# A change to a kernel

A Trainium2 kernel in Tile. Each change is traced through the code before it is run; then its result is given, and at the end why.

## The inputs

From the reference program:

~~~python
D_MODEL = 1024
BATCH = 1
SEQ = 256
DEPTH = 2
CHUNK = 64
Q_BLOCK = 128
NORM_EPS = 1e-6
RWKV_HEADS = 8
RWKV_HEAD_DIM = 64
RWKV_WIDTH = RWKV_HEADS * RWKV_HEAD_DIM
DECAY_LORA = 64
ICLR_LORA = 64
GATE_LORA = 128
DECAY_SCALE = math.exp(-0.5)
LNX_EPS = 64e-5
MLA_HEADS = 8
Q_LORA = 384
KV_LORA = 256
QK_NOPE = 64
QK_ROPE = 32
V_HEAD = 64
ROPE_THETA = 10000.0
D_FF = 2816
N_EXPERTS = 8
TOP_K = 2
D_FF_EXPERT = 3584
N_DENSE = (DEPTH + 1) // 2
N_MOE = DEPTH // 2
SHIFT_SIZES = (RWKV_WIDTH, RWKV_WIDTH, RWKV_WIDTH, DECAY_LORA, ICLR_LORA, GATE_LORA)
REST_SIZES = (Q_LORA, KV_LORA, QK_ROPE, D_MODEL, D_MODEL)
SHIFT_WIDTH = sum(SHIFT_SIZES)
IN_WIDTH = SHIFT_WIDTH + sum(REST_SIZES)
kernel_name = 'hybrid_rwkv7_mla_moe_adaln_block'
~~~

The reference program's inputs, by name, type and shape:

~~~text
x: float32 [1, 256, 1024]
c: float32 [1, 1024]
positions: int32 [1, 256]
ada_w: float32 [2, 2, 1024, 3072]
ada_b: float32 [2, 2, 3072]
norm_mix: float32 [2, 1024]
norm_ffn: float32 [2, 1024]
norm_final: float32 [1024]
w_in: float32 [2, 1024, 4512]
tshift_mu: float32 [2, 1792]
w0: float32 [2, 512]
w_up: float32 [2, 64, 512]
a0: float32 [2, 512]
a_up: float32 [2, 64, 512]
g_up: float32 [2, 128, 512]
k_k: float32 [2, 512]
k_a: float32 [2, 512]
r_k: float32 [2, 8, 64]
lnx_g: float32 [2, 512]
lnx_b: float32 [2, 512]
rwkv_out: float32 [2, 512, 1024]
q_norm: float32 [2, 384]
w_qb: float32 [2, 384, 768]
kv_norm: float32 [2, 256]
w_kvb: float32 [2, 256, 1024]
mla_out: float32 [2, 512, 1024]
w_o: float32 [2, 1024, 1024]
ffn_w1: float32 [1, 1024, 2816]
ffn_w3: float32 [1, 1024, 2816]
ffn_w2: float32 [1, 2816, 1024]
router_w: float32 [1, 1024, 8]
router_b: float32 [1, 8]
moe_w1: float32 [1, 8, 1024, 3584]
moe_w3: float32 [1, 8, 1024, 3584]
moe_w2: float32 [1, 8, 3584, 1024]
~~~

## The kernel

This version passes the check below. Parts that the changes do not touch are left out, as marked.

~~~python
import math
from contextlib import ExitStack
import numpy as np
import concourse.bass as bass
import concourse.tile as tile
from concourse import mybir
from concourse._compat import with_exitstack
import concourse._compat as _compat
def _warn_once_fixed(msg, *args, **kwargs):
    kwargs.pop("level", None)
_compat.warn_once_per_call_stack = _warn_once_fixed
_compat.log.warn_once_per_call_stack = _warn_once_fixed
# ... lines 13 to 21 left out
OP = mybir.AluOpType
# ... lines 23 to 25 left out
D = 1024
T = 256
KB = D // 128
RW = 512
NE = 8
DFF = 2816
DFE = 3584
EPS = 1e-6
LNX_EPS = 64e-5
DECAY_SCALE = math.exp(-0.5)
QK_SCALE = 96 ** -0.5
CAP = 128
def _consts():
# ... lines 39 to 60 left out
    late = {}
# ... lines 62 to 74 left out
(CST, _off0), (CST2, _off1) = _consts()
# ... lines 76 to 91 left out
PRM_OFF["norm_final"] = (_o, 8)
# ... lines 93 to 95 left out
def _pack_params(inp):
    cols = np.empty((128, NPRM), np.float32)
    def put(key, v):
        o, w = PRM_OFF[key]
        cols[:, o:o + w] = np.asarray(v).reshape(w, 128).T
    for l in range(2):
        for n, _ in _PRM:
            put((n, l), inp[n][l])
        for s in range(2):
            put(("ada_b", l, s), inp["ada_b"][l, s])
    put("norm_final", inp["norm_final"])
# ... lines 107 to 116 stand in the diff
        r = len(self.tiles)
        self.tiles.append([ap, n, None])
        for o in range(0, n, piece):
            self.units.append([key, r, o, min(piece, n - o), rep, whole, None])
        return -(-n // piece)
    def load(self, upto):
        while self.loaded < min(upto, len(self.tiles)):
            t = self.tiles[self.loaded]
            k = self.loaded - self.bufs
# ... lines 126 to 132 stand in the diff
            self.k.nc.sync.dma_start(dst, t[0])
            t[2] = raw
            self.loaded += 1
    def used(self, u):
        if u + 1 == len(self.units) or self.units[u + 1][1] > self.units[u][1]:
            r, b, m = self.units[u][1], self.bufs, len(self.more)
            self.load(r + 1 + b + m if r < b else max(2 * b + m, r + 1 + b))
    def splits(self, upto):
        nc = self.k.nc
        while self.split < min(upto, len(self.units)):
            u = self.units[self.split]
            _, r, o, n, rep, whole, _ = u
            self.load(r + 1)
            if not whole:
                src = self.tiles[r][2][:, o:o + n]
                hi = self.ppool.tile([128, self.piece], F32R, name=self.name + "h", tag=self.name + "h", bufs=self.pbufs)
                lo = self.ppool.tile([128, self.piece], F32R, name=self.name + "l", tag=self.name + "l", bufs=self.pbufs)
                if rep:
                    n *= 4
                    src = src.rearrange("p (a b) -> p a b", b=rep).unsqueeze(2).to_broadcast([128, n // (4 * rep), 4, rep])
                    self.k.split(hi[:, :n].rearrange("p (a r b) -> p a r b", r=4, b=rep),
                                 lo[:, :n].rearrange("p (a r b) -> p a r b", r=4, b=rep), src)
# ... lines 155 to 183 left out
class K:
    def __init__(self, ctx, tc, I, out, dbg):
        self.ctx, self.tc, self.nc, self.I, self.out = ctx, tc, tc.nc, I, out
        self.dbg = dbg or {}
    def c(self, name):
        i, o, w = CST_OFF[name]
        return (self.cst2 if i else self.cst)[:, o:o + w]
    def p(self, *key):
        o, w = PRM_OFF[key if len(key) > 1 else key[0]]
        return self.prm[:, o:o + w]
# ... lines 194 to 196 left out
    def split(self, hi, lo, src):
        self.nc.scalar.activation(hi, src, AF.Copy)
        self.nc.vector.tensor_sub(lo, src, hi.bitcast(F32))
# ... lines 200 to 204 left out
    def rsqrt(self, src, n, eps, scale=1.0):
# ... lines 206 to 210 left out
        v.tensor_scalar(m, src, scale, eps, op0=OP.mult, op1=OP.add)
# ... lines 212 to 214 left out
        for _ in range(3):
# ... lines 216 to 219 left out
    def pg(self, name):
        return self.psg.tile([128, 512], F32, name=name, tag="pg")
# ... lines 222 to 232 left out
        ps = self.pg("ada")
# ... lines 234 to 255 left out
    def ada_aside(self, l, s, ch):
        eng = self.nc.gpsimd if ADA_POOL else self.nc.vector
        mod = self.mods[l, s]
        acc = self.ws.pool.tile([128, 512], F32, name="adaT", tag="adaT", bufs=1)
        for t in range(4):
            rv = self.ws.take(("ada", l, s, ch), 2)
# ... lines 262 to 267 left out
            self.ws.taken()
            if t < 3:
                yield 0.0
        def end():
            pc = self.pc("adac")
            for q in range(4):
                self.nc.tensor.matmul(pc[:, q:q + 1], acc[:, q * 128:q * 128 + 128], self.c("one"),
                                      start=q == 0, stop=q == 3, skip_group_check=True)
            self.nc.vector.tensor_add(mod[:, ch * 4:ch * 4 + 4], pc[:, :4],
                                      self.p("ada_b", l, s)[:, ch * 4:ch * 4 + 4])
# ... lines 278 to 286 stand in the diff
            self.sums = self.pg("rms")
        sv = self.sums[:, :4].rearrange("p (a b) -> p a b", a=2)
        v, act = nc.vector, nc.scalar
        if kb == 0:
            self.sq = self.work.tile([128, T], F32, name="sqs", tag="sqs", bufs=1)
            act.activation(self.sq, self.xT[:, kb, :], AF.Square)
            return
        if sq is None:
            sq = self.work.tile([128, T], F32, name="sq", tag="sq", bufs=3)
        act.activation(sq, self.xT[:, kb, :], AF.Square)
        if kb < KB - direct:
            v.tensor_add(self.sq, self.sq, sq)
            if kb < KB - direct - 1:
                return
            sq = self.sq
        def end():
            for tt in range(2):
                nc.tensor.matmul(sv[:, tt, :], sq[:, tt * 128:tt * 128 + 128], self.c("c1024"),
                                 start=kb < KB - direct and tt == 0, stop=kb == KB - 1, skip_group_check=True)
        self.later.append(end)
    def scale(self):
        self.late()
        sv = self.sums[:, :4].rearrange("p (a b) -> p a b", a=2)
        self.sums = None
# ... lines 311 to 314 left out
        for tt in range(2):
# ... lines 316 to 318 left out
    def modulated(self, mod, gname, l, rb, kbs, h):
# ... lines 320 to 325 left out
        for kb in kbs:
            u = self.work.tile([128, T], F32, name="hu", tag="sq", bufs=3)
            hi, lo = h[0][kb], h[1][kb]
# ... lines 329 to 338 left out
        for _ in gen:
# ... lines 340 to 342 left out
    def plan(self, key, ap, nkb, ncol, piece=512):
# ... lines 344 to 349 left out
        ps = ps.rearrange("p (a t) -> p a t", a=2)
# ... lines 351 to 361 left out
    def setup(self):
        nc, ctx, tc, I = self.nc, self.ctx, self.tc, self.I
        self.keep = ctx.enter_context(tc.tile_pool(name="keep", bufs=1))
        self.small = ctx.enter_context(tc.tile_pool(name="small", bufs=2))
        self.work = ctx.enter_context(tc.tile_pool(name="work", bufs=2))
        self.psg = ctx.enter_context(tc.tile_pool(name="psg", bufs=2, space=PSUM))
        self.dram = ctx.enter_context(tc.tile_pool(name="dram", bufs=2, space=DRAM))
        self.mods, self.later, self.sums = {}, [], None
        self.prm = self.keep.tile([128, NPRM], F32, name="prm")
        nc.sync.dma_start(self.prm, I["prm"])
        self.xT = self.keep.tile([128, KB, T], F32, name="xT")
        self.cst = self.keep.tile([128, CST.shape[1]], F32, name="cst")
        pos = self.keep.tile([128, 2], I32, name="pos")
# ... lines 375 to 381 left out
        with tc.tile_pool(name="angle", bufs=1, side="right") as w:
# ... lines 383 to 388 left out
        for tt in range(2):
# ... lines 390 to 411 left out
    def mix_plan(self, l):
        I, w = self.I, self.I["w_in"][l]
# ... lines 414 to 469 left out
    def mix(self, l, order):
        nc, tc = self.nc, self.tc
        with ExitStack() as st:
# ... lines 473 to 475 left out
            self.rp = st.enter_context(tc.tile_pool(name=f"rp{l}", bufs=1, reuse_waits="tile"))
            self.pc = self.pr_
            self.sta = ExitStack()
            self.ra = self.sta.enter_context(tc.tile_pool(name=f"ra{l}", bufs=1, reuse_waits="tile"))
# ... lines 480 to 483 left out
            now, need = 0.0, None
            while dense or chains:
                ready = [c for c in chains if c[1] is None or c[1] in self.done]
                first = min(ready, key=lambda c: c[0], default=None)
# ... lines 488 to 510 left out
    def dense(self, l, st, order):
        nc, tc, I = self.nc, self.tc, self.I
# ... lines 513 to 527 left out
            def f(ps):
                if c == 0:
                    self.pk, self.ksq = self.e4("pk"), self.e4("ksq")
                for b in range(2):
                    j = 2 * c + b
                    shifted(self.pk[:, j, :], ps[:, b, :], 4 + j)
                    act.activation(self.ksq[:, j, :], self.pk[:, j, :], AF.Square, scale=self.p("k_k", l)[:, j:j + 1])
                if c:
                    self.done.add("k")
            return f
        def ev_r(c):
            def f(ps):
                if c == 0:
                    self.pr = self.e4("pr")
                for b in range(2):
                    shifted(self.pr[:, 2 * c + b, :], ps[:, b, :], 2 * c + b)
                if c:
                    self.done.add("r")
            return f
        def ev_v(c):
            def f(ps):
                if c == 0:
                    self.pv = self.rp.tile([128, 4, T], F32, name="pv")
                for b in range(2):
                    shifted(self.pv[:, 2 * c + b, :], ps[:, b, :], 8 + 2 * c + b)
                if c:
                    self.done.add("v")
            return f
        def onto(c):
            mod = self.mods[l, 0]
            def f(ps):
                if c == 0:
                    hg = self.hg = self.small.tile([128, 8], F32, name="hg", tag="hg")
                    v.tensor_scalar(hg, mod[:, 16:24], 0.5, None, op0=OP.mult)
                for b in range(2):
                    kb = 2 * c + b
                    v.scalar_tensor_tensor(self.xT[:, kb, :], ps[:, b, :], self.hg[:, kb:kb + 1], self.xT[:, kb, :],
                                           op0=OP.mult, op1=OP.add)
                    self.square(kb)
                if l == 1:
                    self.route(c)
# ... lines 569 to 571 left out
            def f(ps):
                t = gates[x, c] = gp[0].tile([128, 2, T], F32, name="g" + x, tag="g" + x, bufs=4)
                act.activation(t, ps, AF.Tanh, scale=0.5)
            return f
        def gated(x, c):
            def f(ps):
                g = gates[x, c]
                v.scalar_tensor_tensor(g, g, 1.0, ps, op0=OP.add, op1=OP.mult)
                if c not in merged:
                    merged[c] = g
                    return
                v.tensor_add(g, g, merged[c])
                if not mhl[0]:
                    self.halves(mhl)
                for b in range(2):
                    self.split(mhl[0][2 * c + b], mhl[1][2 * c + b], g[:, b, :])
            return f
        def make(n):
# ... lines 590 to 601 left out
            if n in ("ka", "qa0", "qa1", "kr"):
                if not lr:
                    lr.append(ExitStack())
                    self.lr = lr[0].enter_context(tc.tile_pool(name=f"lr{l}", bufs=1, side="right", reuse_waits="tile"))
# ... lines 606 to 620 left out
        for n, units in order:
            if n == "!scale":
                rs = self.scale()
            elif n == "!spread":
                rb = self.spread(rs)
# ... lines 626 to 629 left out
            elif n == "!kr":
                rs = self.rsqrt(self.ssv[:, :, :, 0], 4, EPS)
# ... lines 632 to 634 left out
            elif n == "!mp":
                yield "beside"
                self.mp = st.enter_context(tc.tile_pool(name=f"mp{l}", bufs=1, reuse_waits="tile"))
                self.done.add("mp")
            elif n == "!gates":
# ... lines 640 to 642 left out
                gp.append(gst.enter_context(tc.tile_pool(name=f"gp{l}", bufs=1, side="right", reuse_waits="tile")))
# ... lines 644 to 671 left out
    def rwkv(self, l):
        nc, I = self.nc, self.I
        v, act, pe = nc.vector, nc.scalar, nc.tensor
        ra, rp, e4 = self.ra, self.rp, self.e4
        ident = self.c("ident")
        def flat(t):
# ... lines 678 to 703 left out
        for tt in range(2):
# ... lines 705 to 735 left out
        pk, sq = self.pk, self.ksq
        ps = self.pr_("hn")
        sv = ps[:, :16].rearrange("p (a h) -> p a h", a=2)
        b8 = self.c("bones8").rearrange("p (j h) -> p j h", j=4)
        for tt in range(2):
# ... lines 741 to 743 left out
        rs = self.rsqrt(ps[:, :16], 16, 1e-12).rearrange("p (a h) -> p a h", a=2)
# ... lines 745 to 750 left out
        kk = e4("kk")
# ... lines 752 to 768 left out
        v.scalar_tensor_tensor(ta, ta, 1.0, kk, op0=OP.add, op1=OP.mult)
# ... lines 770 to 835 left out
        ps = self.pr_("Y0")
# ... lines 837 to 851 left out
        ps = self.pr_("M0")
# ... lines 853 to 859 left out
        ps = self.pr_("Y1")
# ... lines 861 to 868 left out
        ps = self.pr_("T21")
# ... lines 870 to 886 left out
        for tt in range(2):
# ... lines 888 to 945 left out
            rs = self.rsqrt(yss, 8, LNX_EPS, 1.0 / 64)
# ... lines 947 to 962 left out
    def beside(self, l):
# ... lines 964 to 967 left out
        ident, pv, sg = self.c("ident"), self.pv, self.sg
        def flat(t):
            return t.rearrange("p j t -> p (j t)")
        act.activation(sg, sg, AF.Tanh, scale=0.5)
# ... lines 972 to 1013 left out
    def lowrank(self, l, n, his, los):
# ... lines 1015 to 1027 left out
        def f(ps):
            g = self.p(gname, l)
            for b in range(b0, b0 + nb):
                x = ps[:, b - b0, :]
                sq = self.work.tile([128, T], F32, name="msq", tag="sq", bufs=3)
                act.activation(sq, x, AF.Square)
                act.activation(dst[:, 0, b, :], x, AF.Copy, scale=g[:, b:b + 1])
                v.scalar_tensor_tensor(dst[:, 1, b, :], x, g[:, b:b + 1], dst[:, 0, b, :].bitcast(F32),
                                       op0=OP.mult, op1=OP.subtract)
                def end(b=b, sq=sq):
                    for tt in range(2):
                        pe.matmul(self.ssv[:, w, tt, :], sq[:, tt * 128:tt * 128 + 128], self.c(cn),
                                  start=n == "ka" and b == 0 and tt == 0, stop=b == last, skip_group_check=True)
                self.later.append(end)
        return self.proj((l, n), his, los, f, **(dict(ncol=128, per=4) if n == "qa1" else {}))
    def keys(self, l, ch):
        nc, mp, rs = self.nc, self.mp, self.rsk
# ... lines 1045 to 1048 left out
        ps = [self.pj_("kv") for _ in range(2)]
        for kb in range(2):
# ... lines 1051 to 1055 left out
            if kb:
                for tt in range(2):
                    p4 = ps[tt].rearrange("p (h d) -> p h d", h=4)
                    nc.scalar.activation(self.k4[:, tt, ch * 4:ch * 4 + 4, 0:64], p4[:, :, 0:64], AF.Copy,
                                         scale=rs[:, 2 + tt:3 + tt])
# ... lines 1061 to 1063 left out
    def queries(self, l, ch):
        if ch == 0:
            self.q = self.mp.tile([128, 2, 768], F32, name="q")
        ps = self.pj_("pj").rearrange("p (a t) -> p a t", a=2)
        for kb in range(3):
# ... lines 1069 to 1073 left out
            if kb == 2:
                for tt in range(2):
                    self.nc.scalar.activation(self.q[:, tt, ch * 256:(ch + 1) * 256], ps[:, tt, :], AF.Copy,
                                              scale=self.rsk[:, tt:tt + 1])
            yield 6 * MM
    def attend(self, l):
        nc, I = self.nc, self.I
        v, act, pe = nc.vector, nc.scalar, nc.tensor
        ident = self.c("ident")
        yield "mp"
        mp, kr = self.mp, self.kr
        ps = self.pa_("krT")
        for tt in range(2):
# ... lines 1087 to 1111 left out
        es, eTs, qk = {}, {}, {}
# ... lines 1113 to 1116 left out
        def turn(hp):
            out = []
            for src, n in ((k4, "kT"), (q4, "qT")):
                ps = self.pa_("qkT")
                for a in range(2):
                    for tt in range(2):
                        pe.transpose(ps[0:96, (a * 2 + tt) * 128:(a * 2 + tt + 1) * 128], src[:, tt, hp * 2 + a, :], ident)
                dst = both[n][hp % 2]
                dv = dst[0:96].rearrange("p a t -> p (a t)")
                if n == "qT":
                    act.activation(dv, ps[0:96], AF.Copy)
                else:
                    v.tensor_copy(dv, ps[0:96])
                out.append(dst)
            qk[hp] = out
        def scores(hp, tt):
# ... lines 1133 to 1141 left out
            rs = self.small.tile([128, 2], F32, name="rsum", tag="rsum")
# ... lines 1143 to 1148 left out
        def turned(hp, tt):
            nt = tt + 1
            pt = self.pa_("pT")
            for a in range(2):
                for kt in range(nt):
                    i = a * nt + kt
                    pe.transpose(pt[:, i * 128:i * 128 + 128], es[hp, tt][:, a, kt * 128:kt * 128 + 128], ident)
            eT = eTs[hp, tt] = mp.tile([128, 4, 128], F32, name="eT", tag="eT", bufs=2)
            act.activation(eT[:, :2 * nt, :].rearrange("p i q -> p (i q)"), pt[:, :256 * nt], AF.Copy)
# ... lines 1158 to 1184 left out
    def ffn_plan(self):
        I = self.I
        nfb = DFF // 128
        def ada(tiles):
            for key, ap, n, kw in tiles:
                self.ws.add(key, ap, n, **kw)
        ada(self.ada_plan(0, 1, 4))
        steps = [t for x in AFTER for t in self.ada_plan(*x)]
        for fb in range(nfb + 1):
            for w in ("ffn_w1", "ffn_w3", "ffn_w2"):
                if w == "ffn_w2":
                    if fb:
                        self.ws.add((w, fb - 1), I[w][(fb - 1) * 128:fb * 128, :], 1024, 512)
                elif fb < nfb:
                    self.ws.add((w, fb), I[w][fb], 1024, 512)
                if self.ffn_step(fb, w):
                    ada([steps.pop(0)])
    def ffn_step(self, fb, w):
        return 2 <= fb < 16 and w != "ffn_w2"
    def ffn(self):
        nc, tc = self.nc, self.tc
# ... lines 1206 to 1217 stand in the diff
            fp = st.enter_context(tc.tile_pool(name="fp", bufs=2))
            acc = [psa.tile([128, 2, T], F32, name=f"acc{i}") for i in range(4)]
            self.pc = lambda name: psh.tile([128, 2, T], F32, name="psh")[:, 0, :]
            for i, _ in enumerate(self.aside(self.ada(0, 1, 4))):
                if i == 1:
                    rs = self.scale()
            rb = self.spread(rs)
            his, los = h = [], []
            for _ in self.modulated(mod, "norm_ffn", 0, rb, range(KB), h):
                pass
            behind = None
            ada = self.aside(x for a in AFTER for x in self.ada(*a))
            for fb in range(nfb + 1):
                if fb < nfb:
                    ps = psh.tile([128, 2, T], F32, name="psh")
                    for i, w in enumerate(("ffn_w1", "ffn_w3")):
                        for k0 in (0, 4):
                            whi, wlo = self.ws.take((w, fb), 4)
                            for k in range(4):
                                kb = k0 + k
                                self.mm3(ps[:, i, :], whi[:, k, :], wlo[:, k, :], his[kb], los[kb],
                                         start=kb == 0 and i == 0, stop=kb == KB - 1)
                        if self.ffn_step(fb, w):
                            next(ada)
                if behind:
                    ahi, alo = behind
                    for b0 in (0, 4):
                        whi, wlo = self.ws.take(("ffn_w2", fb - 1), 4)
# ... lines 1246 to 1249 left out
                if fb < nfb:
# ... lines 1251 to 1256 left out
                    self.split(ahi, alo, a)
                    behind = ahi, alo
            self.late()
            for kb in range(KB):
                v.scalar_tensor_tensor(self.xT[:, kb, :], acc[kb // 2][:, kb % 2, :], mod[:, 16 + kb:17 + kb],
                                       self.xT[:, kb, :], op0=OP.mult, op1=OP.add)
                self.square(kb)
        self.dump("x2_0", self.xT)
    def route_begin(self, st, l):
        nc, tc = self.nc, self.tc
        mod = self.mods[l, 1]
# ... lines 1268 to 1274 stand in the diff
        nc.vector.scalar_tensor_tensor(self.gs, mod[:, 8:16], 1.0, self.p("norm_ffn", l), op0=OP.add, op1=OP.mult)
        self.sb = pool.tile([128, 8], F32, name="sb")
        ps = self.pg("sb")[:, :8]
        for kb in range(KB):
            nc.tensor.matmul(ps, mod[:, kb:kb + 1].to_broadcast([128, 128]), rw[:, kb, :], start=kb == 0, stop=kb == KB - 1)
        nc.vector.tensor_add(self.sb, ps, rb)
        self.lT = self.pr_("lgT")[0:8, :T]
    def route(self, c):
        v, act, pe = self.nc.vector, self.nc.scalar, self.nc.tensor
        x = [self.xg.tile([128, 2, T], F32R, name=f"xg{i}", tag=f"xg{i}") for i in range(2)]
        for b in range(2):
            kb = 2 * c + b
            act.activation(x[0][:, b, :], self.xT[:, kb, :], AF.Copy, scale=self.gs[:, kb:kb + 1])
            v.scalar_tensor_tensor(x[1][:, b, :], self.xT[:, kb, :], self.gs[:, kb:kb + 1], x[0][:, b, :].bitcast(F32),
                                   op0=OP.mult, op1=OP.subtract)
        def logits():
            for b in range(2):
                kb = 2 * c + b
                for i in range(4):
                    pe.matmul(self.lT, self.rs2[i // 2][:, kb, :], x[i % 2][:, b, :], start=kb == 0 and i == 0,
                              stop=kb == KB - 1 and i == 3)
        def turn():
            for i in range(2):
                pt = self.pa_("xgT").rearrange("p (t b d) -> p t b d", t=2, b=2)
                for tt in range(2):
                    for b in range(2):
                        pe.transpose(pt[:, tt, b, :], x[i][:, b, tt * 128:tt * 128 + 128].bitcast(F32), self.c("ident"))
                dst = self.ht[i][:, :, c * 256:c * 256 + 256].rearrange("p t (b d) -> p t b d", b=2)
                if i and c < 3:
                    v.tensor_copy(dst, pt)
                else:
                    act.activation(dst, pt, AF.Copy)
        self.later += [logits, turn]
    def route_end(self):
        self.lgT = self.work.tile([128, T], F32, name="lgT", tag="sq", bufs=3)[0:8]
        self.nc.scalar.activation(self.lgT, self.lT, AF.Copy)
    def moe(self, l):
        nc, tc, I = self.nc, self.tc, self.I
# ... lines 1313 to 1323 stand in the diff
        lv = ps[:, :16].rearrange("p (a e) -> p a e", a=2)
        for tt in range(2):
            pe.transpose(lv[:, tt, :], self.lgT[:, tt * 128:tt * 128 + 128], self.c("ident")[0:8, 0:8])
        rs = self.scale()
        self.rs = [mk.tile([128, 2], F32R, name=f"rs{i}") for i in range(2)]
        def t28(name):
            return mk.tile([128, 2, 8], F32, name=name)
        def t21(name):
            return mk.tile([128, 2, 1], F32, name=name)
        lg, w, rank, ind = t28("lg"), t28("lw"), t28("rank"), t28("ind")
        for tt in range(2):
            v.scalar_tensor_tensor(lg[:, tt, :], lv[:, tt, :], rs[:, tt:tt + 1], self.sb, op0=OP.mult, op1=OP.add)
        self.split(*self.rs, rs)
        self.dump("lg", lg)
        cmp, eq = (self.work.tile([128, T], F32, name=n, tag="sq", bufs=3)[:, :128]
                   .rearrange("p (a b c) -> p a b c", a=2, b=8) for n in ("cmp", "eq"))
        mine, other = (x.to_broadcast([128, 2, 8, 8]) for x in (lg.unsqueeze(3), lg.unsqueeze(2)))
        v.tensor_tensor(eq, other, mine, op=OP.is_equal)
        v.tensor_tensor(cmp, other, mine, op=OP.is_gt)
        v.tensor_mul(eq, eq, self.c("first").rearrange("p (a b) -> p a b", a=8).unsqueeze(1).to_broadcast([128, 2, 8, 8]))
        v.tensor_add(cmp, cmp, eq)
        v.tensor_reduce(rank, cmp, axis=AX.X, op=OP.add)
        v.tensor_scalar(ind, rank, 2.0, None, op0=OP.is_lt)
        ps = self.pg("pos")
# ... lines 1348 to 1350 left out
        pos = t28("place")
        v.tensor_copy(pos.rearrange("p a e -> p (a e)"), ps[:, :16])
        comb = t28("comb")
        mxc = mk.tile([1, 1], I32, name="mxc")
        def weights():
            d, p1, p2 = t21("d"), t21("p1"), t21("p2")
            ohs, ms = [], []
            for r in range(2):
                m, oh = t21(f"m{r}"), t28(f"oh{r}")
                v.tensor_scalar(oh, rank, float(r), None, op0=OP.is_equal)
                v.tensor_mul(w, oh, lg)
                v.tensor_reduce(m, w, axis=AX.X, op=OP.add)
                ohs.append(oh)
                ms.append(m)
# ... lines 1365 to 1369 left out
            v.tensor_mul(comb, ohs[0], p1.to_broadcast([128, 2, 8]))
            v.tensor_mul(w, ohs[1], p2.to_broadcast([128, 2, 8]))
            v.tensor_add(comb, comb, w)
            self.dump("comb", comb)
            over = mk.tile([1, 8], F32, name="over")
            ps = self.pg("cnt")
            pe.matmul(ps[0:32, 0:8], self.c("ones")[:, 0:32], ind[:, 0, :], start=True, stop=False)
# ... lines 1377 to 1446 stand in the diff
                e, f = x
                for w in ("moe_w1", "moe_w3"):
                    for k0 in (0, 4):
                        ws.add((w, e, f), I[w][e, k0 * 128:k0 * 128 + 512, f * 512:f * 512 + 512]
                               .rearrange("(k p) n -> p k n", p=128), 2048)
            if y:
                e, f = y
                for k0 in (0, 2):
                    r = f * 512 + k0 * 128
                    ap = I["moe_w2"][e, r:r + 256, :]
                    if y == seq[-1]:
# ... lines 1458 to 1464 stand in the diff
        def up(e, f, hg, wsl, behind):
            i = e % 2
            hps = []
            for w in ("moe_w1", "moe_w3"):
                if behind and w == "moe_w3":
                    behind[2] = turned(behind[2])
                ps = self.pshh.tile([128, 512], F32, name="ph", tag="p" + w)
                for k0 in range(0, 8, 2):
# ... lines 1473 to 1478 stand in the diff
                                 start=kb == 0, stop=kb == 7)
                hps.append(ps)
            a = self.ex.tile([128, 512], F32, name="ea", tag="ea", bufs=1)
            act.activation(a, hps[0], AF.Silu)
            v.scalar_tensor_tensor(a, a, wsl[:, i:i + 1], hps[1], op0=OP.mult, op1=OP.mult)
            return a
        def turned(a):
            pt = self.pg("aT")
            for k in range(4):
                pe.transpose(pt[:, k * 128:k * 128 + 128], a[:, k * 128:k * 128 + 128], self.c("ident"))
            ahi = self.ex.tile([128, 512], F32R, name="eahi", tag="eahi", bufs=1)
            alo = self.ex.tile([128, 512], F32R, name="ealo", tag="ealo", bufs=1)
            self.split(ahi, alo, pt)
            return ahi, alo
        def down(e, f, aT, py, selT, then=None):
            ahi, alo = aT
            ends, last = f == nf - 1, e == NE - 1 and f == nf - 1
            for p in range(4):
                whi, wlo = ws.take(("moe_w2", e, f), 2)
                for j in range(2):
                    c, kk = (p // 2, p % 2 * 2 + j) if last else (j, p)
# ... lines 1500 to 1542 stand in the diff
                a = up(e, f, hg, wsl, behind)
                now = [e, f, a, py, selT]
                if behind:
# ... lines 1546 to 1572 stand in the diff
        self.hx = self.ctx.enter_context(tc.tile_pool(name="hx", bufs=1, side="right"))
        with ExitStack() as st:
            wp = st.enter_context(tc.tile_pool(name="wp", bufs=2))
            self.ws = Stream(self, wp, "w", 1024, 5, 512, 4, 3)
            orders = [self.mix_plan(0)]
            self.ffn_plan()
            orders.append(self.mix_plan(1))
            sq = [], []
            self.halves(sq)
            for kb in range(KB):
                self.square(kb, sq[1][kb].bitcast(F32), 0)
# ... lines 1584 to 1592 left out
def tile_kernel(ctx: ExitStack, tc: tile.TileContext, I, out, dbg=None, stop=None):
    K(ctx, tc, I, out, dbg).run(stop)
def tiled(w, n):
    L, kk, nn = w.shape
    return np.ascontiguousarray(w.reshape(L, kk // 128, 128, nn // n, n).transpose(0, 3, 2, 1, 4)).reshape(
        L, nn // n, 128, kk // 128 * n)
def layout(inputs):
# ... lines 1600 to 1602 left out
    first = [1536, 512, 768, 0, 256, 1024, 1280, 2176, 1792]
# ... lines 1604 to 1634 left out
def kernel(**inputs):
# ... lines 1636 to 1639 left out
    I = {k: nc.dram_tensor(f"in_{k}_dram", a.shape, mybir.dt.from_np(a.dtype), kind="ExternalInput").ap()
# ... lines 1641 to 1646 left out
~~~

## The check

Each version is built for the chip and then run in the instruction-level simulator with its race detector on. The run must end, and the outputs must be finite and agree with the reference within bounds. A version can fail by a data race, a semaphore race, a deadlock, NaN or inf, wrong values, a read of memory that it has not written, or a refusal by the build. The simulator fills memory that was never written with NaN and refuses most reads of bytes that still belong to an earlier tile. Tile gives a tile its slot at its first write; tiles of one tag take their slots in the order in which the code first writes them, while other ready work may be reordered; a deadlock over slots is found when the kernel is built.

## Change 1, to the kernel above

~~~diff
--- before.py
+++ after.py
@@ -107,10 +107,10 @@
     put("c", inp["c"][0])
     return cols
 class Stream:
-    def __init__(self, k, pool, name, raw, bufs, piece, pbufs, ahead, ppool=None, more=()):
+    def __init__(self, k, pool, name, raw, bufs, piece, pbufs, ahead, ppool=None, more=(), slots=0):
         self.k, self.pool, self.ppool, self.name = k, pool, ppool or pool, name
         self.raw, self.bufs, self.piece, self.pbufs, self.ahead = raw, bufs, piece, pbufs, ahead
-        self.more = more
+        self.more, self.slots = more, slots
         self.tiles, self.units, self.loaded, self.split, self.pos = [], [], 0, 0, 0
     def add(self, key, ap, n, piece=None, rep=None, whole=False):
         piece = n if whole else piece or self.piece
@@ -126,7 +126,7 @@
             if 0 <= k < len(self.more):
                 raw = self.more[k]()
             else:
-                raw = self.pool.tile([128, self.raw], F32, name=self.name + "r", tag=self.name + "r", bufs=self.bufs)
+                raw = self.pool.tile([128, self.raw], F32, name=self.name + "r", tag=self.name + "r", bufs=max(self.bufs, self.slots))
             dst = raw[:, :t[1]]
             if len(t[0].shape) == 3:
                 dst = dst.rearrange("p (a b) -> p a b", a=t[0].shape[1])
@@ -278,9 +278,9 @@
         self.later.append(end)
         yield 0.4
     def late(self, n=None):
-        for f in self.later[:n]:
+        now, self.later = self.later[:n], self.later[n:] if n is not None else []
+        for f in now:
             f()
-        del self.later[:n]
     def square(self, kb, sq=None, direct=2):
         nc = self.nc
         if kb == 0 and self.sums is None:
@@ -1206,12 +1206,6 @@
         v, act = nc.vector, nc.scalar
         mod = self.mods[0, 1]
         nfb = DFF // 128
-        I = self.I
-        self.cst2 = self.keep.tile([128, CST2.shape[1]], F32, name="cst2")
-        nc.gpsimd.dma_start(self.cst2, I["cst2"])
-        self.router = self.keep.tile([128, 8, 8], F32, name="rw"), self.keep.tile([128, 8], F32, name="rb")
-        nc.gpsimd.dma_start(self.router[0], I["router_w"].rearrange("(k p) e -> p k e", p=128))
-        nc.gpsimd.dma_start(self.router[1], I["router_b"].partition_broadcast(128))
         with ExitStack() as st:
             psa = st.enter_context(tc.tile_pool(name="psacc", bufs=1, space=PSUM))
             psh = st.enter_context(tc.tile_pool(name="psh", bufs=2, space=PSUM))
@@ -1268,7 +1262,11 @@
         pool = self.ctx.enter_context(tc.tile_pool(name="ht", bufs=1, side="right", reuse_waits="tile"))
         self.xg = st.enter_context(tc.tile_pool(name="xg", bufs=1, side="right", reuse_waits="tile"))
         self.ht = [pool.tile([128, 2, D], F32R, name=f"ht{i}") for i in range(2)]
-        rw, rb = self.router
+        self.cst2 = pool.tile([128, CST2.shape[1]], F32, name="cst2")
+        rw, rb = pool.tile([128, 8, 8], F32, name="rw"), pool.tile([128, 8], F32, name="rb")
+        nc.sync.dma_start(rw, self.I["router_w"].rearrange("(k p) e -> p k e", p=128))
+        nc.sync.dma_start(rb, self.I["router_b"].partition_broadcast(128))
+        nc.sync.dma_start(self.cst2, self.I["cst2"])
         self.rs2 = [self.xg.tile([128, 8, 8], F32R, name=f"rw{i}") for i in range(2)]
         self.split(*self.rs2, rw)
         self.gs = pool.tile([128, 8], F32, name="gs1")
@@ -1313,11 +1311,11 @@
         v, act, pe = nc.vector, nc.scalar, nc.tensor
         mod = self.mods[l, 1]
         st = self.ctx
-        mk, ex, ef, es, eq = (st.enter_context(tc.tile_pool(name=n, bufs=1, reuse_waits="tile"))
-                              for n in ("mk", "ex", "ef", "es", "eq"))
+        ef, ex, eq, es, mk = (st.enter_context(tc.tile_pool(name=n, bufs=1, reuse_waits="tile"))
+                              for n in ("ef", "ex", "eq", "es", "mk"))
         self.ex, self.es, self.eq = ex, es, eq
         self.ef = lambda tag: ef.tile([128, 2 * D], F32R, name=tag, tag=tag)
-        ws = self.expert_stream([lambda tag=tag: self.ef(tag).bitcast(F32) for tag in ("hg0", "hg1", "ey")])
+        ws = self.expert_stream(10, [lambda tag=tag: self.ef(tag).bitcast(F32) for tag in ("hg0", "hg1", "ey")])
         ws.load(ws.bufs + len(ws.more))
         ws.splits(4)
         ps = self.pg("lg")
@@ -1377,70 +1375,82 @@
             pe.matmul(ps[0:32, 0:8], self.c("ones")[:, 0:32], ind[:, 1, :], start=False, stop=True)
             v.tensor_copy(over, ps[0:1, 0:8])
             v.tensor_reduce(mxc, over, axis=AX.X, op=OP.max)
-        self.later.append(weights)
+        self.todo, self.pending = [], [weights]
         self.comb, self.ind, self.pos, self.gate2, self.shift2 = comb, ind, pos, mod[:, 16:24], mod[:, 0:8]
         with ExitStack() as s2:
             self.pshh = s2.enter_context(tc.tile_pool(name="pshh", bufs=2, space=PSUM))
             self.psy = s2.enter_context(tc.tile_pool(name="psy", bufs=1, space=PSUM))
-            self.experts(self.c("slots"), ws)
+            self.experts(ws)
             cnt = nc.values_load(mxc, min_val=0, max_val=256)
             with tc.If(cnt > CAP):
-                slots2 = mk.tile([128, 128], F32, name="slots2")
-                v.tensor_scalar(slots2, self.c("slots"), float(CAP), None, op0=OP.add)
-                self.experts(slots2, self.expert_stream(), self.sums)
+                self.pos = t28("place2")
+                v.tensor_scalar(self.pos, pos, float(-CAP), None, op0=OP.add)
+                self.experts(self.expert_stream(8), False)
             self.final()
-    def tokens(self, e0, slots, first=False):
+    def tokens(self, e0, first=False):
         nc = self.nc
         v, act, pe = nc.vector, nc.scalar, nc.tensor
         ident = self.c("ident")
         sel = self.ex.tile([128, 2, 2, 128], F32R, name="sel", tag="sel")
         selT = self.ex.tile([128, 2, T], F32R, name="selT", tag="selT", bufs=2)
         wsl = self.ex.tile([128, 2], F32, name="wsl", tag="wsl", bufs=2)
-        for i in range(2):
-            e = e0 + i
-            for tt in range(2):
-                v.tensor_scalar(sel[:, tt, i, :], slots, self.pos[:, tt, e:e + 1], self.ind[:, tt, e:e + 1],
-                                op0=OP.is_equal, op1=OP.mult)
-        ps = self.pg("rsS")[:, :T]
-        for n in range(4):
-            pe.matmul(ps, self.rs[n // 2][:, n % 2:n % 2 + 1].to_broadcast([128, 128]), sel[:, n % 2].rearrange("p e s -> p (e s)"),
-                      start=n == 0, stop=n == 3)
         rss = self.ex.tile([128, T], F32, name="rss", tag="rss")
-        v.tensor_copy(rss, ps)
         if e0 // 2 % 2:
             hg = [self.ef(f"hg{i}") for i in range(2)]
         else:
             hg = [self.hx.tile([128, KB, T], F32R, name=n, tag=n).rearrange("p k t -> p (k t)") for n in ("hhi", "hlo")]
         hg = [x.rearrange("p (k e s) -> p k e s", k=KB, e=2) for x in hg]
-        for kq in range(4):
-            ps = self.psy.tile([128, 512], F32, name="py0", tag=f"py{kq // 2}") if kq % 2 and first else self.pg("hg")
-            for k in range(2):
-                kb = 2 * kq + k
-                pk, shift = ps[:, k * T:k * T + T], self.shift2[:, kb:kb + 1]
-                for n in range(4):
-                    pe.matmul(pk, self.ht[n // 2][:, n % 2, kb * 128:kb * 128 + 128], sel[:, n % 2].rearrange("p e s -> p (e s)"),
-                              start=k == 0 and n == 0, stop=n == 3, skip_group_check=True)
-                hi, lo = (x[:, kb].rearrange("p e s -> p (e s)") for x in hg)
-                u = self.work.tile([128, T], F32, name="su", tag="sq", bufs=3)
-                v.tensor_mul(u, pk, rss)
-                act.activation(hi, u, AF.Identity, bias=shift, scale=1.0)
-                v.scalar_tensor_tensor(lo, u, shift, hi.bitcast(F32), op0=OP.add, op1=OP.subtract)
-        def back():
-            for i in range(2):
+        flat = [sel[:, tt].rearrange("p e s -> p (e s)") for tt in range(2)]
+        def find(i):
+            for tt in range(2):
                 e = e0 + i
-                ps = self.pg("selT")
-                for tt in range(2):
-                    pe.transpose(ps[:, tt * 128:tt * 128 + 128], sel[:, tt, i, :].bitcast(F32), ident)
-                v.tensor_copy(selT[:, i, :], ps[:, :T])
-                ps = self.pg("wsl")
-                for tt in range(2):
-                    pe.matmul(ps[:, 0:8], sel[:, tt, i, :].bitcast(F32), self.comb[:, tt, :], start=tt == 0, stop=tt == 1)
-                v.tensor_copy(wsl[:, i:i + 1], ps[:, e:e + 1])
-        self.later.append(back)
+                v.tensor_scalar(sel[:, tt, i, :], self.c("slots"), self.pos[:, tt, e:e + 1], self.ind[:, tt, e:e + 1],
+                                op0=OP.is_equal, op1=OP.mult)
+        def norm():
+            ps = self.pg("rsS")[:, :T]
+            for n in range(4):
+                pe.matmul(ps, self.rs[n // 2][:, n % 2:n % 2 + 1].to_broadcast([128, 128]), flat[n % 2], start=n == 0, stop=n == 3)
+            if first:
+                v.tensor_copy(rss, ps)
+            else:
+                act.activation(rss, ps, AF.Copy)
+        pk = [None]
+        def gather(kb):
+            if kb % 2 == 0:
+                pk[0] = self.psy.tile([128, 512], F32, name="py0", tag=f"py{kb // 4}") if kb // 2 % 2 and first else self.pg("hg")
+            ps, shift = pk[0][:, kb % 2 * T:kb % 2 * T + T], self.shift2[:, kb:kb + 1]
+            for n in range(4):
+                pe.matmul(ps, self.ht[n // 2][:, n % 2, kb * 128:kb * 128 + 128], flat[n % 2],
+                          start=kb % 2 == 0 and n == 0, stop=n == 3, skip_group_check=True)
+            hi, lo = (x[:, kb].rearrange("p e s -> p (e s)") for x in hg)
+            u = self.work.tile([128, T], F32, name="su", tag="sq", bufs=3)
+            v.tensor_mul(u, ps, rss)
+            act.activation(hi, u, AF.Identity, bias=shift, scale=1.0)
+            v.scalar_tensor_tensor(lo, u, shift, hi.bitcast(F32), op0=OP.add, op1=OP.subtract)
+        def back(i):
+            e = e0 + i
+            ps = self.pg("selT")
+            for tt in range(2):
+                pe.transpose(ps[:, tt * 128:tt * 128 + 128], sel[:, tt, i, :].bitcast(F32), ident)
+            act.activation(selT[:, i, :], ps[:, :T], AF.Copy)
+            ps = self.pg("wsl")
+            for tt in range(2):
+                pe.matmul(ps[:, 0:8], sel[:, tt, i, :].bitcast(F32), self.comb[:, tt, :], start=tt == 0, stop=tt == 1)
+            v.tensor_copy(wsl[:, i:i + 1], ps[:, e:e + 1])
+        self.todo += [lambda i=i: find(i) for i in range(2)] + [norm]
+        self.todo += [lambda kb=kb: gather(kb) for kb in range(KB)]
+        if first:
+            self.step(len(self.todo))
+        self.todo += self.pending + [lambda i=i: back(i) for i in range(2)]
+        self.pending = []
         return hg, selT, wsl
-    def expert_stream(self, more=()):
+    def step(self, n=1):
+        for f in self.todo[:n]:
+            f()
+        del self.todo[:n]
+    def expert_stream(self, bufs=10, more=()):
         I, nf = self.I, DFE // 512
-        ws = Stream(self, self.es, "e", 2048, 10, 1024, 4, 3, self.eq, more)
+        ws = Stream(self, self.es, "e", 2048, bufs, 1024, 4, 3, self.eq, more, 10)
         seq = [(e, f) for e in range(NE) for f in range(nf)]
         for x, y in zip(seq + [None], [None] + seq):
             if x:
@@ -1458,7 +1468,7 @@
                         ap = I["moe_w2"][e, f * 512:f * 512 + 512, k0 * 256:k0 * 256 + 512]
                     ws.add(("moe_w2", e, f), ap.rearrange("(k p) n -> p k n", p=128), 2048)
         return ws
-    def experts(self, slots, ws, sums=None):
+    def experts(self, ws, first=True):
         nc, tc, I = self.nc, self.tc, self.I
         v, act, pe = nc.vector, nc.scalar, nc.tensor
         nf = DFE // 512
@@ -1473,6 +1483,7 @@
                     whi, wlo = ws.take((w, e, f), 2)
                     if k0 == 4:
                         self.late()
+                    self.step()
                     for k in range(2):
                         kb = k0 + k
                         self.mm3(ps, hg[0][:, kb, i, :], hg[1][:, kb, i, :], whi[:, k, :], wlo[:, k, :],
@@ -1500,43 +1511,48 @@
                     self.mm3(py[c], ahi[:, kk * 128:kk * 128 + 128], alo[:, kk * 128:kk * 128 + 128],
                              whi[:, j, :], wlo[:, j, :], start=f == 0 and kk == 0, stop=ends and kk == 3)
                 if then and p == 0:
-                    then[2] = turned(then[2])
+                    with tc.high_priority(200):
+                        then[2] = turned(then[2])
                 if ends and p == 1:
                     y = self.ef("ey").rearrange("p (i c n) -> p i c n", i=2, c=2)
                 if last and p == 1:
                     self.split(y[:, 0, 0, :], y[:, 1, 0, :], py[0])
                 if last and p == 2:
                     back(e, 0, y, selT)
+                    back(e, 2, y, selT)
             if last:
                 self.split(y[:, 0, 1, :], y[:, 1, 1, :], py[1])
-                back(e, 1, y, selT)
+                back(e, 4, y, selT)
+                back(e, 6, y, selT)
+                self.late()
+                self.late()
             elif ends:
                 for c in range(2):
-                    self.split(y[:, 0, c, :], y[:, 1, c, :], py[c])
-                for c in range(2):
-                    back(e, c, y, selT)
-        def back(e, c, y, selT):
-            for kk in range(4 * c, 4 * c + 4, 2):
-                ps = self.pg("sct").rearrange("p (a t) -> p a t", a=2)
-                for a in range(2):
-                    n = (kk + a) % 4 * 128
-                    for j in range(2):
-                        pe.matmul(ps[:, a, :], y[:, j, c, n:n + 128], selT[:, e % 2, :], start=a == 0 and j == 0, stop=j == 1,
-                                  skip_group_check=True)
+                    self.todo.append(lambda c=c: self.split(y[:, 0, c, :], y[:, 1, c, :], py[c]))
+                for kk in range(0, KB, 2):
+                    self.todo.append(lambda kk=kk: back(e, kk, y, selT))
+        def back(e, kk, y, selT):
+            ps = self.pg("sct").rearrange("p (a t) -> p a t", a=2)
+            for a in range(2):
+                n = (kk + a) % 4 * 128
+                for j in range(2):
+                    pe.matmul(ps[:, a, :], y[:, j, kk // 4, n:n + 128], selT[:, e % 2, :], start=a == 0 and j == 0, stop=j == 1,
+                              skip_group_check=True)
+            if e == NE - 1:
                 self.late()
-                for a in range(2):
-                    kb = kk + a
-                    v.scalar_tensor_tensor(self.xT[:, kb, :], ps[:, a, :], self.gate2[:, kb:kb + 1], self.xT[:, kb, :],
-                                           op0=OP.mult, op1=OP.add)
-                    if e == NE - 1:
-                        if kb == 0 and sums is None:
-                            self.sums = self.pshh.tile([128, 512], F32, name="ph", tag="pmoe_w1")
-                        self.square(kb)
-            if e < NE - 1 or c:
-                self.late()
-        behind, nxt = None, self.tokens(0, slots, True)
+            for a in range(2):
+                kb = kk + a
+                v.scalar_tensor_tensor(self.xT[:, kb, :], ps[:, a, :], self.gate2[:, kb:kb + 1], self.xT[:, kb, :],
+                                       op0=OP.mult, op1=OP.add)
+                if e == NE - 1:
+                    if kb == 0 and first:
+                        self.sums = self.pshh.tile([128, 512], F32, name="ph", tag="pmoe_w1")
+                    self.square(kb, direct=4)
+                    self.turn_out(kb, first)
+        behind, nxt = None, self.tokens(0, True)
         for e in range(NE):
             if e % 2 == 0:
+                self.step(len(self.todo) if e else 0)
                 hg, selT, wsl = nxt
             py = [self.psy.tile([128, 512], F32, name=f"py{c}", tag=f"py{c}") for c in range(2)]
             for f in range(nf):
@@ -1546,27 +1562,35 @@
                     down(*behind, now if e == NE - 1 and f == nf - 1 else None)
                 behind = now
                 if e % 2 and f == nf - 4 and e < NE - 1:
-                    nxt = self.tokens(e + 1, slots)
+                    nxt = self.tokens(e + 1)
         down(*behind)
+    def turn_out(self, kb, first):
+        pe, act, v = self.nc.tensor, self.nc.scalar, self.nc.vector
+        if kb == 0 and first:
+            self.fin = self.es.tile([128, 2048], F32, name="er", tag="er", bufs=10).rearrange("p (q t d) -> p q t d", q=2, t=2)
+        if kb % 4 == 0:
+            self.turning = [self.pshh.tile([128, 512], F32, name="fo", tag="pmoe_w3") for _ in range(2)]
+        def scaled(ps=self.turning):
+            o = self.work.tile([128, T], F32, name="fg", tag="sq", bufs=3)
+            act.activation(o, self.xT[:, kb, :], AF.Copy, scale=self.p("norm_final")[:, kb:kb + 1])
+            def turn():
+                for tt in range(2):
+                    pe.transpose(ps[tt][:, kb % 4 * 128:kb % 4 * 128 + 128], o[:, tt * 128:tt * 128 + 128], self.c("ident"))
+                if kb % 4 == 3:
+                    v.tensor_copy(self.fin[:, kb // 4, 0, :], ps[0])
+                    act.activation(self.fin[:, kb // 4, 1, :], ps[1], AF.Copy)
+            self.later.append(turn)
+        self.later.append(scaled)
     def final(self):
-        nc, v, act, pe = self.nc, self.nc.vector, self.nc.scalar, self.nc.tensor
-        g = self.p("norm_final")
-        ps = [self.psy.tile([128, 512], F32, name=f"py{c}", tag=f"py{c}") for c in range(2)]
-        ps += [self.pg("fo") for _ in range(2)]
-        for kb in range(KB):
-            o = self.es.tile([128, 2048], F32, name="er", tag="er", bufs=10)[:, :T]
-            act.activation(o, self.xT[:, kb, :], AF.Copy, scale=g[:, kb:kb + 1])
-            for tt in range(2):
-                pe.transpose(ps[2 * (kb // 4) + tt][:, kb % 4 * 128:kb % 4 * 128 + 128], o[:, tt * 128:tt * 128 + 128], self.c("ident"))
         rs = self.scale()
         for q in range(2):
             for tt in range(2):
                 o = self.es.tile([128, 2048], F32, name="er", tag="er", bufs=10)[:, :512]
                 if tt:
-                    v.tensor_scalar(o, ps[2 * q + tt], rs[:, tt:tt + 1], None, op0=OP.mult)
+                    self.nc.vector.tensor_scalar(o, self.fin[:, q, tt, :], rs[:, tt:tt + 1], None, op0=OP.mult)
                 else:
-                    act.activation(o, ps[2 * q + tt], AF.Copy, scale=rs[:, tt:tt + 1])
-                (nc.sync, nc.scalar)[tt].dma_start(self.out[tt * 128:tt * 128 + 128, q * 512:q * 512 + 512], o)
+                    self.nc.scalar.activation(o, self.fin[:, q, tt, :], AF.Copy, scale=rs[:, tt:tt + 1])
+                (self.nc.sync, self.nc.scalar)[tt].dma_start(self.out[tt * 128:tt * 128 + 128, q * 512:q * 512 + 512], o)
     def run(self, stop=None):
         tc = self.tc
         self.setup()
~~~

### Trace

1. The hunks in order.
 - `Stream`: new `slots`; `er` tiles get `bufs=max(self.bufs, self.slots)`.
 - `late`: takes its list out before running it.
 - `ffn`: loses the allocation and gpsimd loads of `cst2` and the router.
 - `route_begin`: allocates these in pool `ht` and loads them on sync.
 - `moe`: opens its pools in another order, moves `weights` to `self.pending`, and builds `place2` for the second pass.
 - `tokens`: cut into `find`, `norm`, `gather`, `back` closures in `self.todo`, run by `step`.
 - `expert_stream`: takes a depth.
 - `up`: calls `self.step()` for each `k0`.
 - `down`: uses `tc.high_priority(200)`, defers the `py` splits and scatters, and feeds `turn_out`.
 - `turn_out`: uses tags `pmoe_w3`, `sq`, `er`. `final` reads `self.fin`.

2. `late`. The conditional binds only to the second tuple element, so n=None gives (all, []), and n gives the prefix and the rest. Are closures appended while running kept? `self.later` is replaced before the loop, so `scaled` appending `turn` lands in the new list. Closed.

3. `cst2` and router. Who reads them before `route_begin`? Previously `cst2` was first made in `ffn`, after mix(0), so the code shared by both mixes cannot use it. The printed readers (`slots`, `first`, `ones`) are in the moe phase; the choice of late constants is left out. `rw` is written by its DMA before `self.split(*self.rs2, rw)`, and `rb` before the `sb` add. Pool `ht` lives on `self.ctx`, to the end. The bytes moved from `keep` to `ht`, so the sum at the moe stage is unchanged. Sync may issue plain DMAs. Whether an unseen `ffn` line uses the removed `I` cannot be read here; the verdict does not rest on it.

4. Pools in `moe`. The names and targets match one to one (ef, ex, eq, es, mk). The tiles keep their sizes; `place2` is 64 bytes and the 512-byte `slots2` is gone. No growth.

5. `weights` ordering. In tokens(0, True), `todo` = 2 find + norm + 8 gathers = 11, all stepped at once. Then `pending` and 2 backs join. At e=0 `step(0)` runs nothing. In up(0,0) the first three takes run weights, back(0), back(1), and the end of up reads `wsl[:, 0:1]`. So `comb` is written before back reads it, and `wsl` before the multiply. `mxc` is also written before `values_load`.

6. Later tokens. nf=7, so tokens(e+1) is called at f=3, after down for f=2. It adds 13 closures; f=4 runs 8 and f=5 the remaining 5. At the even e `step(len)` finds none left.
 `sel` has one slot: the old one was read last by its two backs, long before. `selT` has two: at e=3 the third replaces the pair-0 one, whose last reader is expert 1's scatter, run at e=2, f=1. `hhi`/`hlo` for e0=4 replace a pair last read at e=1. `hg0`/`hg1` for e0=2 come after stream raws 10 and 11 were consumed. `rss` likewise has its readers behind it.

7. Deferred `py` read. Could down(e+1, 0) overwrite `py` before the splits of expert e? down(e, 6) runs in iteration (e+1, 0) and queues 2 splits and 4 scatters. up(e+1, 1) makes 8 steps and runs all six. Only after it does down(e+1, 0) first write the new py0/py1. The splits are traced first and the new tile needs the old one's release. Closed. `y`, `py`, `selT` and `e` are locals of that `down` call, so the lambdas do not see later values.

8. `pg` has two slots. A gather holds one between even kb and odd kb. At most `aT` comes between them, from `turned` at `moe_w3`. Two slots suffice. Backs release theirs at once.

9. `high_priority` around `turned`. `eahi` has bufs=1 and down(7,5) still reads the old one for p=1..3. Does the raised split block the weight splits those matmuls need? Its tile gets a slot only once the old tile's accessors are placed, so raised priority cannot put it ahead of them. The transposes need only `ea` and a `pg` slot. Whether the method takes an argument is not in the printed lines.

10. The tail, tag `sq` with 3 slots. Before back(4), `later` holds turn0, turn1, scaled2, end3, scaled3. Its late frees o0, o1 and writes o2, o3. kb=4 writes sq4, kept for end4. kb=5 wants a fourth slot while turn2 is traced only in back(6)'s late. Is that a cycle? turn2 needs o2, the identity and bank pair A, already held; it does not depend on sq5. back(6)'s `sct` uses the `pg` slot freed by back(2). So turn2 can be placed as other ready work, o2 is released, and sq5 follows.
 The same at kb=7: o4, o5, sq6 are live; turn4 needs pair B, which needs the copies after turn3 into `fin`. Neither copy depends on sq7. No cycle.

11. Closures at the end. The late inside back(6) makes turn4, turn5; the two final lates run those, end6, scaled6, end7, scaled7, then turn6 and turn7. Nothing is left over. `ps=self.turning` is bound at definition: kb 0..3 use pair A, 4..7 pair B, each tag `pmoe_w3` with two slots.

12. Sums with direct=4: kb 1..3 add to `self.sq`, kb=3 issues the start at tt=0, and 4..7 accumulate. tt=1 finds its bits clear and overwrites, as the Trainium skill's PSUM page states for a later group in disjoint columns. The stop is at kb=7.
 PSUM: psg 2 + pshh 4 + psy 2 = 8 banks.

13. Second pass under `If`. `fin` holds one of the 10 `er` slots; the stream of depth 8 keeps at most 8, total 9. `self.sums` holds one `pmoe_w1` slot and one stays for `up`. `self.fin` is rewritten from the updated xT and sums restart at kb=3. slots == pos − 128 equals the earlier slots + 128 == pos. `todo` and `pending` are empty on entry.

14. `final`: [128, 2048] as (q 2, t 2, d 512) is filled for both q and both t, then scaled per token and stored at rows tt and columns q. The result equals xT·g·rs. ACT and DVE may read those PSUM banks, and the stores come from SBUF.

15. Weighed: the riskiest new access is the fourth `sq` tile in the tail, closed by `turn` depending only on earlier tiles; next is the deferred `py` split, closed by the 8 steps before down(e+1, 0). The remaining doubt is left-out lines and the builder's handling of `high_priority(200)`. The forecast is a pass.

Verdict before the run: it passes the check (chance of passing: 80 in 100).

### Result

The version passed the check.

## Why change 1 passed

A near version read memory that it had not written, or went out of bounds:

~~~text
RuntimeError: Attempt to read data for sbuf tensor comb_10161 (id: 1543) accessed memory that's potentially conflicting with
  - oT0_7954 (line 644, id: 1242)
~~~

From that version to this one (the hunks that bear on the fault; 12 others are left out):

~~~diff
--- before.py
+++ after.py
@@ -1376,5 +1376,5 @@
             v.tensor_copy(over, ps[0:1, 0:8])
             v.tensor_reduce(mxc, over, axis=AX.X, op=OP.max)
-        self.later.append(weights)
+        self.todo, self.pending = [], [weights]
         self.comb, self.ind, self.pos, self.gate2, self.shift2 = comb, ind, pos, mod[:, 16:24], mod[:, 0:8]
         with ExitStack() as s2:
@@ -1442,5 +1442,6 @@
         if first:
             self.step(len(self.todo))
-        self.todo += [lambda i=i: back(i) for i in range(2)]
+        self.todo += self.pending + [lambda i=i: back(i) for i in range(2)]
+        self.pending = []
         return hg, selT, wsl
     def step(self, n=1):
~~~

The easiest break is the order of `weights` and `back`. `back(i)` multiplies by `self.comb[:, tt, :]`, and only `weights` writes `comb`. Now `self.todo, self.pending = [], [weights]` and `self.todo += self.pending + [lambda i=i: back(i) for i in range(2)]` put all three in one list. In up(0,0), `self.step()` runs once per `k0`: `weights` at k0=0, `back(0)` at 2, `back(1)` at 4. `wsl` is therefore written before the end of `up` reads it.

The near version kept `self.later.append(weights)` while `todo` held the two backs. Its `self.step()` ran `back(0)` at k0=0 and `back(1)` at k0=2, but `self.late()` first ran at `k0 == 4`. The matmul thus read `comb` before any write gave it a slot. The message names this: a read of `comb_10161` in memory potentially conflicting with `oT0_7954`, an earlier tile. That `back(0)` is the reader is likely, since the message names no instruction.

The kernel before the change was protected by one list: `weights`, then `back`, both in `self.later`.

The rule comes from the check and the message: a tile must be written before it is read, in traced order.

The trace in hindsight. The forecast was right. Step 5 decided it: three takes run `weights`, `back(0)`, `back(1)`, which is exactly what the near version lacked. Recounted: 13 closures run as 8 and 5, six deferred items against 8 steps, 8 PSUM banks, 9 of 10 `er` slots. Step 15 ranked the fourth `sq` tile and the `py` split as riskiest and did not name the `comb` order, though step 5 had closed it. Step 3 rested on left-out lines. Step 9 guessed at the builder's slot handling under `high_priority(200)`, and step 10 relied on reordering of ready work. The pass settles for the build and simulator that both are accepted; it does not show the mechanism, and a chip was not run.

To carry over. When deferred work is split over two queues drained at different points of a loop, run the first trip by hand and check that the closure that first writes each tile is called before any closure that reads it.
